# A change to a kernel

A Trainium2 kernel in Tile for eight cores. Each change is traced through the code before it is run; then its result is given, and at the end why.

## The inputs

From the reference program:

~~~python
D_MODEL = 1024
BATCH = 1
SEQ = 256
DEPTH = 2
HEAD_DIM = 64
H_A = 4
H_B = 4
H_C = 8
D_MIX = (H_A + H_B + H_C) * HEAD_DIM
IDX_HEADS = 8
IDX_DIM = 64
TOPK_MAX = 256
DILATIONS = ((128, 1), (512, 4), (2048, 16))
Q_BLOCK = 128
D_FF = 2816
N_MOD = 9
IN_COLS = 3 * D_MIX + IDX_HEADS * IDX_DIM + IDX_DIM + IDX_HEADS
EPS = 1e-6
kernel_name = 'hybrid_dsa_stickbreak_dilated_macaron_adaln'
_drawn_inputs = setup_float32
def setup_float32(seed: int = 0) -> dict:
    key = jax.random.key(0)
    ks = jax.random.split(key, 24)
    f32 = jnp.float32
    L, D = DEPTH, D_MODEL
    def nrm(k, shape, scale):
        return jax.random.normal(k, shape, f32) * scale
    def gain(k, shape):
        return 1.0 + 0.05 * jax.random.normal(k, shape, f32)
    return {
        'x': nrm(ks[0], (BATCH, SEQ, D), 1.0),
        'c': nrm(ks[1], (BATCH, D), 1.0),
        'w_ada': nrm(ks[2], (L, D, N_MOD * D), 0.5 * D ** -0.5),
        'b_ada': nrm(ks[3], (L, N_MOD * D), 0.02),
        'norm_ffn1': gain(ks[4], (L, D)),
        'w_gate1': nrm(ks[5], (L, D, D_FF), D ** -0.5),
        'w_up1': nrm(ks[6], (L, D, D_FF), D ** -0.5),
        'w_down1': nrm(ks[7], (L, D_FF, D), D_FF ** -0.5),
        'norm_mix': gain(ks[8], (L, D)),
        'w_in': nrm(ks[9], (L, D, IN_COLS), D ** -0.5),
        'qn_a': gain(ks[10], (L, HEAD_DIM)),
        'kn_a': gain(ks[11], (L, HEAD_DIM)),
        'qn_c': gain(ks[12], (L, HEAD_DIM)),
        'kn_c': gain(ks[13], (L, HEAD_DIM)),
        'g_out': gain(ks[14], (L, D_MIX)),
        'w_out': nrm(ks[15], (L, D_MIX, D), D_MIX ** -0.5),
        'norm_ffn2': gain(ks[16], (L, D)),
        'w_gate2': nrm(ks[17], (L, D, D_FF), D ** -0.5),
        'w_up2': nrm(ks[18], (L, D, D_FF), D ** -0.5),
        'w_down2': nrm(ks[19], (L, D_FF, D), D_FF ** -0.5),
    }
def setup_float32(seed=0):
    import zlib
    import numpy as np
    out = dict(_drawn_inputs(seed))
    spreads = {}
    factors = {'norm_ffn1': 3.479,
     'qn_a': 6.543,
     'kn_a': 7.548,
     'qn_c': 5.5,
     'kn_c': 6.939,
     'norm_ffn2': 4.286}
    for name, (base, spread) in spreads.items():
        noise = np.random.default_rng([zlib.crc32(name.encode()), seed]).standard_normal(out[name].shape)
        drawn = base * np.exp(spread * noise) if base else spread * noise
        out[name] = jnp.asarray(drawn.astype(out[name].dtype))
    for name, factor in factors.items():
        out[name] = (out[name] * factor).astype(out[name].dtype)
    return out
def setup_inputs():
    return {k: jnp.asarray(v).astype(jnp.bfloat16) for k, v in setup_float32(0).items()}
~~~

## The kernel

This version passes the check below. Parts that the changes do not touch are left out, as marked.

~~~python
import contextlib
import numpy as np
import concourse.bass as bass
from concourse import mybir
BF = mybir.dt.bfloat16
H16 = mybir.dt.float16
F32 = mybir.dt.float32
I32 = mybir.dt.int32
ALU = mybir.AluOpType
ACT = mybir.ActivationFunctionType
AX = mybir.AxisListType
GROUPS = [list(range(8))]
CORES = ("core_a", "core_b", "hbm")
NEG = -1.0e30
DEPTH = 4
EPS = 1e-6
MB = [(0, 128), (128, 128), (256, 96)]
def input_shard_spec():
    return {
        "x": (None, None, CORES),
        "c": (None, CORES),
        "w_ada": (None, CORES, None),
# ... lines 23 to 33 left out
def _consts():
# ... lines 35 to 37 left out
    T = np.arange(256)
# ... lines 39 to 49 left out
    def split(b):
        b = np.maximum(b, -60000.0)
        hi = b.astype(np.float16)
        return np.stack([hi, (b - hi.astype(np.float32)).astype(np.float16)], axis=-2)
    ba = np.zeros((8, 128, 256), np.float32)
    bc = np.zeros((8, 128, 384), np.float32)
    cnt = (dist <= 128) * 1 + (dist % 4 == 0) * 1 + (dist % 16 == 0) * 1
    cnt = np.where(causal, cnt, 0)
    lc = np.where(cnt > 0, np.log(np.maximum(cnt, 1)), NEG).astype(np.float32)
    for r in range(8):
# ... lines 60 to 62 left out
        full = np.where(cnt > 0, -sc[r] * dist, 0).astype(np.float32) + lc
        bc[r, :, 0:128] = full[0:128, 0:128]
        bc[r, :, 128:384] = full[128:256]
    c["biasa"] = split(ba)
    c["biasc"] = split(bc)
    mb = np.where(dist > 0, 0, -30000.0).astype(np.float16)[:, ::-1]
    c["maskb"] = np.ascontiguousarray(mb).reshape(2, 128, 256)
# ... lines 70 to 74 left out
def kernel(tc, ins, outs):
    ET = mybir.EngineType
    with tc.manual_schedule(engines={ET.PE, ET.DVE, ET.Activation, ET.SP}):
        _body(tc, ins, outs[0])
def _body(tc, ins, out):
    nc = tc.nc
    cn = {k: nc.inline_tensor(v, name="c_" + k) for k, v in _consts().items()}
    with contextlib.ExitStack() as es:
# ... lines 83 to 85 left out
        def mm_tile(shape, dt=F32, name="mm"):
            return ps.tile(shape, dt, name=name, tag="mm", bufs=6)
        def sm_tile(shape, dt=F32, name="sm"):
            return ps.tile(shape, dt, name=name, tag="sm", bufs=2)
        def tmp(shape, dt, name, bufs=1):
            return rot.tile(shape, dt, name=name, tag=name, bufs=bufs)
        def mm(*a, **k):
            return nc.tensor.matmul(*a, **k)
        SYNC = mybir.DependencyInfo(mybir.DependencyClass.Sync, mybir.DependencyReason.DATA)
        chain = []
        todo = []
        def start(dst, src, after=None):
            i = nc.sync.dma_start(out=dst, in_=src)
            if after is not None:
                tc.add_manual_dep(i.ins, after.ins.name, SYNC, reason="gate")
            if len(chain) >= DEPTH:
                tc.add_manual_dep(i.ins, chain[-DEPTH].ins.name, SYNC, reason="pace")
            chain.append(i)
        def dma(dst, src):
            todo.append((dst, src))
        def issue(n=None, after=None):
            n = len(todo) if n is None else n
            for dst, src in todo[:n]:
                start(dst, src, after)
            del todo[:n]
        rows = pool.tile([64, 128], BF, name="rows")
        nc.vector.memset(rows[:], 0.0)
        ada = {0: pool.tile([128, 9216], BF, name="ada0"), 1: None}
        def load_ada(l, m0, m1):
            dma(ada[l][:, m0 * 1024:m1 * 1024], ins["w_ada"][l][:, m0 * 1024:m1 * 1024])
        def load_const(name, shape, src, dt):
            t = pool.tile(shape, dt, name=name)
            dma(t[:], src)
            return t
        crow = pool.tile([1, 128], BF, name="crow")
        nc.sync.dma_start(out=crow[:], in_=ins["c"][:, :])
        scr = pool.tile([128, 1], F32, name="scr")
        scr2 = pool.tile([128, 1], F32, name="scr2")
        nc.vector.memset(scr[:], 1.0)
        one = pool.tile([1, 1], BF, name="one")
        nc.vector.memset(one[:], 1.0)
        def table(fn):
            nc.scalar.activation(scr2[:], scr[:], fn)
# ... lines 129 to 134 left out
        ident16 = pool.tile([128, 128], H16, name="ident16")
        identb = pool.tile([128, 128], BF, name="identb")
        identf = pool.tile([128, 128], F32, name="identf")
        nc.sync.dma_start(out=ident16[:], in_=cn["ident16"][:, :])
        x0 = pool.tile([128, 2, 128], BF, name="x0")
# ... lines 140 to 145 left out
        cond = pool.tile([128, 1], H16, name="cond")
        nc.scalar.activation(cond[:], pc_[:], ACT.Silu)
        nc.vector.tensor_copy(identb[:], ident16[:])
        def load_gu(l, i):
            r = []
            for n, nm in (("wg", "w_gate"), ("wu", "w_up")):
                t = pool.tile([128, 8, 352], BF, name=f"{n}{l}{i}", tag=n, bufs=2)
                s = ins[f"{nm}{i}"][l].rearrange("(j p) f -> p j f", p=128)
                for a in range(2):
                    dma(t[:, 4 * a:4 * a + 4], s[:, 4 * a:4 * a + 4])
                r.append(t)
            return r
        def load_down(l, i):
            d = pool.tile([128, 3, 1024], BF, name=f"wd{l}{i}", tag="wd", bufs=2)
            for b in range(2):
                dma(d[:, b, :], ins[f"w_down{i}"][l][b * 128:b * 128 + 128, :])
            dma(d[0:96, 2, :], ins[f"w_down{i}"][l][256:352, :])
            return d
        def alloc_in(l):
            return (pool.tile([128, 8, 648], BF, name=f"wi{l}"), pool.tile([128, 8, 512], BF, name=f"wh{l}"))
        def load_heads(l, cols):
            for dst, off, idx in cols:
                dma(win[l][1][:, :, dst:dst + 64], ins["w_in"][l][:, bass.ds(idx * 64 + off, 64)].rearrange("(j p) f -> p j f", p=128))
        def load_v(l):
            load_heads(l, ((256, 512, hd), (320, 1864, hd), (384, 3144, pid)))
        def load_in(l, part):
            w = ins["w_in"][l]
            ti, th = win[l]
            if part == 0:
                s = w[:, 768:1352].rearrange("(j p) f -> p j f", p=128)
                for a in range(4):
                    dma(ti[:, 2 * a:2 * a + 2, 0:512], s[:, 2 * a:2 * a + 2, 0:512])
                load_heads(l, ((448, 1352, hd),))
            else:
                dma(ti[:, :, 576:648], w[:, 1280:1352].rearrange("(j p) f -> p j f", p=128))
                dma(ti[:, :, 512:576], w[:, bass.ds(hd * 64 + 1608, 64)].rearrange("(j p) f -> p j f", p=128))
                load_heads(l, ((0, 0, hd), (64, 2120, pid), (128, 256, hd), (192, 2632, pid)))
        def load_out(l):
            t = pool.tile([128, 12, 128], BF, name=f"wo{l}")
            dma(t[0:64, 0:8], ins["w_out"][l][512:1024, :].rearrange("(k p) f -> p k f", p=64))
            dma(t[64:128, 0:8], ins["w_out"][l][0:512, :].rearrange("(k p) f -> p k f", p=64))
            dma(t[0:64, 8:12], ins["w_out"][l][0:256, :].rearrange("(k p) f -> p k f", p=64))
            return t
# ... lines 189 to 201 left out
        cst = pool.tile([128, 1], BF, name="cst")
        nc.vector.memset(cst[:], 1.0 / 1024)
        zlim = pool.tile([128, 2], F32, name="zlim")
        nc.vector.memset(zlim[:, 0:1], 640.0)
        nc.vector.memset(zlim[:, 1:2], 80.0)
        phalf = pool.tile([128, 8], F32, name="phalf")
        nc.vector.memset(phalf[:], -0.5)
        gsc = pool.tile([128, 3], F32, name="gsc")
        nc.vector.memset(gsc[:], 0.5)
        nc.vector.memset(gsc[:, 1:2], 1.0)
        cmean = pool.tile([128, 128], BF, name="cmean")
        nc.vector.memset(cmean[:], 1.0 / 128)
        wz = pool.tile([128, 512], H16, name="wz")
        nc.vector.memset(wz[:], 0.0)
        def warm(n):
            t = mm_tile([128, 512], name="warm")
            for i in range(n):
                mm(t[:], lhsT=ident16[:], rhs=wz[:], start=True, stop=True)
        def exchange(dst, src, stream, **kw):
            with tc.collective(replica_groups=GROUPS, shared_outs=[dst], sems=1, stream=stream) as cc:
                (recv,) = cc.sems
                inc = cc.remote_dma_broadcast_einops(dst, src, remote_sem=recv, **kw)
                cc.wait_inc(recv, inc, acquire=[dst])
        def gather(dst, src, stream):
            exchange(dst, src, stream, repeat="R p f -> S p R f")
        def a2a(dst, src, stream):
            exchange(dst, src, stream, rearrange="R p S f -> S p R f")
        md = {l: pool.tile([128, 9], F32, name=f"md{l}") for l in range(2)}
        gain = {l: pool.tile([128, 3], F32, name=f"gain{l}") for l in range(2)}
        gates = {l: pool.tile([128, 3], F32, name=f"gate{l}") for l in range(2)}
        mods_mm = []
        def mods_mms(l, ms, p, i0, i1):
            for i, m in enumerate(ms[i0:i1], i0):
                for b in range(8):
                    x = mm(p[:, i, b:b + 1], lhsT=ada[l][:, m * 1024 + b * 128:m * 1024 + b * 128 + 128], rhs=cond[:], start=True, stop=True)
            return x
        def mods_send(l, ms, name, p=None, i0=0):
            nm = len(ms)
            if p is None:
                p = sm_tile([128, nm, 8], name="pm" + name)
            mods_mm.append(mods_mms(l, ms, p, i0, nm))
            ms_ = pool.tile([128, 8, nm], F32, name="ms" + name)
            nc.scalar.copy(ms_[:], p[:].rearrange("p m b -> p b m"))
            mr = pool.tile([128, 8, nm], F32, name="mr" + name)
            a2a(mr[:], ms_[:], "M")
            return mr
        def mods_recv(l, mr, nm, name, spans):
            red = pool.tile([128, nm], F32, name="red" + name)
            first = nc.vector.tensor_reduce(out=red[:], in_=mr[:].rearrange("p r m -> p m r"), axis=AX.X, op=ALU.add)
            o = 0
            for a, b in spans:
                nc.vector.tensor_add(md[l][:, a:b], red[:, o:o + b - a], colt[:, l * 9 + a:l * 9 + b])
                o += b - a
            return first
        def gain_cols(l, s0, s1):
            nc.vector.scalar_tensor_tensor(out=gain[l][:, s0:s1], in0=md[l][:, 3 * s0 + 1:3 * s1 - 1:3], scalar=1.0,
                                           in1=colt[:, 18 + 2 * s0 + l:17 + 2 * s1 + l:2], op0=ALU.add, op1=ALU.mult)
        def gate_cols(l, s0, s1):
            nc.vector.tensor_mul(gates[l][:, s0:s1], md[l][:, 3 * s0 + 2:3 * s1:3], gsc[:, s0:s1])
        mra = mods_send(0, [0, 1], "a")
        issue(2, mods_mm[-1])
        PW = 132
        def col_pay():
            return tmp([128, PW], H16, "pay", 4)
        xT = [pool.tile([128, 128], F32, name=f"xT{h}") for h in range(2)]
# ... lines 267 to 271 left out
        colt = pool.tile([128, 32], F32, name="colt")
        sq0 = []
        for h in range(2):
            nc.vector.tensor_copy(xT[h][:], xp[:, h * 128:(h + 1) * 128])
            sq0.append(tmp([128, 128], BF, "sq", 2))
            nc.scalar.activation(sq0[h][:], xT[h][:], ACT.Square)
        nc.vector.tensor_copy(colt[:], rt[:])
        nc.vector.tensor_copy(identf[:], ident16[:])
        pay0 = [col_pay() for _ in range(2)]
        def x_pre(l, s):
            pay = col_pay()
            nc.gpsimd.tensor_copy(pay[:, 128:130], md[l][:, 3 * s:3 * s + 1].to_broadcast([128, 2]))
            return pay
        def x_first(l, s, h, pay):
            sq = tmp([128, 128], BF, "sq", 2)
            nc.scalar.activation(sq[:], xT[h][:], ACT.Square)
            nc.scalar.mul(pay[:, 0:128], xT[h][:], gain[l][:, s:s + 1])
            return pay, sq
        def x_send(ctx, h, rcv):
            pay, sq = ctx
            st = sm_tile([128, 1], name="st")
            mm(st[:], lhsT=sq[:], rhs=cst[:], start=True, stop=True)
            x = nc.vector.tensor_scalar(out=pay[:, 130:132].bitcast(F32), in0=st[:], scalar1=EPS / 8, scalar2=None, op0=ALU.add)
            gather(rcv[:, h].bitcast(I32), pay[:].bitcast(I32), "AB"[h])
            return x
        sh = {}
        def shift_cols(l):
            p = pool.tile([128, 2], H16, name=f"shp{l}")
            nc.vector.tensor_copy(p[:], md[l][:, 3:4].to_broadcast([128, 2]))
            sh[l] = pool.tile([128, 8, 2], H16, name=f"sh{l}")
            gather(sh[l][:].bitcast(I32), p[:].bitcast(I32), "M")
        def new_rcv(l, s):
            return pool.tile([128, 2, 8, PW], H16, name=f"rcv{l}{s}", tag=f"rcv{s}")
        def residual(p, l, s, h):
            nc.vector.scalar_tensor_tensor(out=xT[h][:], in0=p, scalar=gates[l][:, s:s + 1], in1=xT[h][:], op0=ALU.mult, op1=ALU.add)
        def ffn(l, i, s, rcv, nxt, prev, loads=(0, 0, 0, 0, 0), hook=None):
# ... lines 308 to 311 left out
            def r_first(h):
                ms = tmp([128, 1], F32, "msf", 2)
                nc.vector.tensor_reduce(out=ms[:], in_=rcv[:, h, :, 130:132].bitcast(F32).rearrange("p k c -> p c k"), axis=AX.X, op=ALU.add)
                rc = tmp([128, 1], F32, "rcf", 2)
                nc.gpsimd.tensor_tensor(out=rc[:], in0=ms[:], in1=phalf[:, 0:1], op=ALU.pow)
                return rc
            P, T, SG, BC = {}, {}, {}, {}
            def gu_mm(h, b, q):
                o, n = MB[b]
                m = 128 if h else 129
                P[h, b, q] = mm_tile([128, m], name="pgu")
                w = (wg, wu)[q]
                xs = [mm(P[h, b, q][0:n, :], lhsT=w[:, j, o:o + n], rhs=rcv[:, h, j, 0:m], start=(j == 0), stop=(j == 7)) for j in range(8)]
                return xs[0]
            def rbcast(h, rc):
                rp = sm_tile([128, 128], name="rp")
                mm(rp[:], lhsT=rc[:].to_broadcast([128, 128]), rhs=identf[:], start=True, stop=True)
                rb[h] = tmp([128, 128], F32, "rbf", 2)
                nc.scalar.copy(rb[h][:], rp[:])
            def g_evac(h, b):
                n = MB[b][1]
                p = P[h, b, 0]
                T[h, b] = t1 = tmp([128, 2, 128], F32, "t1", 3)
                SG[h, b] = sg = tmp([128, 128], F32, "sg", 3)
                if h == 0:
                    BC[b] = tmp([128, 2], F32, "bcol", 4)
                    nc.vector.tensor_copy(BC[b][0:n, 0:1], p[0:n, 128:129])
                nc.vector.tensor_mul(t1[0:n, 0, :], p[0:n, 0:128], rb[h][0:n, :])
                nc.scalar.activation(sg[0:n, :], t1[0:n, 0, :], ACT.Silu, bias=BC[b][0:n, 0:1])
            def u_evac(h, b):
                n = MB[b][1]
                p = P[h, b, 1]
                nc.vector.tensor_mul(T[h, b][0:n, 1, :], p[0:n, 0:128], rb[h][0:n, :])
                if h == 0:
                    nc.vector.tensor_copy(BC[b][0:n, 1:2], p[0:n, 128:129])
            def hidden(h, b):
                n = MB[b][1]
                nc.vector.scalar_tensor_tensor(out=hid[h][0:n, b, :], in0=T[h, b][0:n, 1, :], scalar=BC[b][0:n, 1:2],
                                               in1=SG[h, b][0:n, :], op0=ALU.add, op1=ALU.mult)
            def down(h):
                snd = tmp([128, 8, 128], H16, "snd", 2)
                p = [mm_tile([128, 2, 128], name="pd") for _ in range(4)]
                for b, (o, n) in enumerate(MB):
                    for r in range(8):
                        mm(p[r // 2][:, r % 2, :], lhsT=d[0:n, b, r * 128:(r + 1) * 128], rhs=hid[h][0:n, b, :],
                           start=(b == 0 and r % 2 == 0), stop=(b == 2), skip_group_check=True)
                for r in range(4):
                    x = (nc.scalar.copy if r % 2 else nc.vector.tensor_copy)(snd[:, 2 * r:2 * r + 2, :], p[r][:])
                issue(loads[2 + 2 * h], x)
                rs = pool.tile([128, 8, 128], H16, name=f"rs{l}{i}{h}", tag=f"rs{i}{h}")
                a2a(rs[:], snd[:], "AB"[h])
                return rs
            def finish(h, rs):
                if nxt is None:
                    def last():
                        po = mm_tile([128, 128], name="po")
                        mm(po[:], lhsT=xT[h][:], rhs=identf[:], start=True, stop=False)
                        for k in range(8):
                            mm(po[:], lhsT=rs[:, k, :], rhs=dgate[:], start=False, stop=(k == 7))
                        xo = tmp([128, 128], BF, "xo", 2)
                        nc.vector.tensor_copy(xo[:], po[:])
                        gather(fin[:, h], xo[:], "AB"[h])
                        nc.sync.dma_start(out=out[0, h * 128:(h + 1) * 128, :], in_=fin[:, h].rearrange("p r f -> p (r f)"))
                    return last, lambda: None
                nl, ns, nr = nxt
                box = []
                def a():
                    acc = mm_tile([128, 128], name="acc")
                    for k in range(8):
                        mm(acc[:], lhsT=ident16[:], rhs=rs[:, k, :], start=(k == 0), stop=(k == 7))
                    pay = x_pre(nl, ns)
                    residual(acc[:], l, s, h)
                    box.append(x_first(nl, ns, h, pay))
                def b():
                    return x_send(box[0], h, nr)
                return a, b
            rc = r_first(0)
            issue(loads[0], gu_mm(0, 0, 0))
            gu_mm(0, 0, 1)
            gu_mm(0, 1, 0)
            rbcast(0, rc)
            g_evac(0, 0)
            u_evac(0, 0)
            prev[0]()
            gu_mm(0, 2, 0)
            g_evac(0, 1)
            hidden(0, 0)
            gu_mm(0, 1, 1)
            issue(loads[1], prev[1]())
            u_evac(0, 1)
            g_evac(0, 2)
            hidden(0, 1)
            gu_mm(0, 2, 1)
            u_evac(0, 2)
            hidden(0, 2)
            if nxt is None:
                dgate = tmp([128, 128], H16, "dgate")
                nc.vector.tensor_scalar(out=dgate[:], in0=ident16[:], scalar1=gates[l][:, s:s + 1], scalar2=None, op0=ALU.mult)
            fA = finish(0, down(0))
            rc = r_first(1)
            post = hook() if hook else None
            gu_mm(1, 0, 0)
            gu_mm(1, 0, 1)
            gu_mm(1, 1, 0)
            rbcast(1, rc)
            if post:
                post()
            g_evac(1, 0)
            u_evac(1, 0)
            g_evac(1, 1)
            gu_mm(1, 2, 0)
            hidden(1, 0)
            fA[0]()
            gu_mm(1, 1, 1)
            u_evac(1, 1)
            g_evac(1, 2)
            hidden(1, 1)
            gu_mm(1, 2, 1)
            u_evac(1, 2)
            issue(loads[3], fA[1]())
            hidden(1, 2)
            end = finish(1, down(1))
            if i == 1:
                nc.scalar.preload_act_table_set("natural_log_exp_and_others")
            return end
        def diag(dst, n, col):
            nc.vector.tensor_scalar(out=dst, in0=ident16[0:n, 0:n], scalar1=col, scalar2=None, op0=ALU.mult)
        def rsqrt(dst, src, n):
            t = tmp([128, n], F32, "ln", 2)
            nc.scalar.activation(t[:], src, ACT.Ln)
            nc.scalar.activation(dst, t[:], ACT.Exp, scale=-0.5)
        def mix(l, rm, nxt, prev, loads, hook, hook2):
            ti, th = win[l]
            rm_st = rm[:, :, :, 130:132].bitcast(F32)
            ms, rc = [None, None], [None, None]
            rib = tmp([128, 256], H16, "rib")
            rbq = tmp([128, 256], F32, "rbq")
            msr = tmp([128, 256], BF, "msr")
            qsl = bass.ds(hf * 128, 128)
            hs = (slice(0, 128), slice(128, 256))
            def own(j):
                return rm[:, bass.ds(hf, 1), j, 0:128].rearrange("p o t -> p (o t)")
            def stats(h):
                ms[h] = tmp([128, 1], F32, "ms", 2)
                nc.vector.tensor_reduce(out=ms[h][:], in_=rm_st[:, h].rearrange("p k c -> p c k"), axis=AX.X, op=ALU.add)
            def spread(h):
                rp = sm_tile([128, 128], name="rp2")
                mm(rp[:], lhsT=ms[h][:].to_broadcast([128, 128]), rhs=identf[:], start=True, stop=True)
                ln = tmp([128, 128], F32, "lnm", 2)
                nc.scalar.activation(ln[:], rp[:], ACT.Ln)
                nc.scalar.activation(rib[:, hs[h]], ln[:], ACT.Exp, scale=0.5)
                nc.scalar.activation(rbq[:, hs[h]], ln[:], ACT.Exp, scale=-0.5)
                nc.scalar.mul(msr[:, hs[h]], rp[:], EPS)
            def col_rc(h):
                rc[h] = tmp([128, 1], F32, "rc", 2)
                rsqrt(rc[h][:], ms[h][:], 1)
            def proj_kk(h, n):
                p = mm_tile([128, n], name="pkk")
                for j in range(8):
                    x = mm(p[:], lhsT=ti[:, j, 512:640], rhs=rm[:, h, j, 0:n], start=(j == 0), stop=False, skip_group_check=True)
                    if h == 1 and j == 0:
                        issue(loads[1], x)
                return p
            def proj_qk(h, n):
                p = mm_tile([128, 2, n], name="pqk")
                for q in range(2):
                    for j in range(8):
                        mm(p[:, q, :], lhsT=th[:, j, q * 128:q * 128 + 128], rhs=rm[:, h, j, 0:n],
                           start=(q == 0 and j == 0), stop=False, skip_group_check=True)
                return p
            def proj_v(h):
                for j in range(8):
                    mm(pv[:, h, :], lhsT=rm[:, h, j, 0:128], rhs=th[:, j, 256:448], start=(h == 0 and j == 0), stop=False, skip_group_check=True)
                rank1(pv[:, h, :], rib[0:1, hs[h]], br[:, 0:192])
            def rank1(dst, lhsT, rhs):
                mm(dst, lhsT=lhsT, rhs=rhs, start=False, stop=True, skip_group_check=True)
            KK = tmp([128, 256], H16, "KK")
            ki2 = tmp([128, 256], H16, "ki2")
            QK = tmp([128, 2, 256], H16, "QK")
            Q1, K1 = QK[:, 0, :], QK[:, 1, :]
            V = tmp([128, 2, 192], H16, "V")
            def evac_kk(h, p):
                nc.vector.tensor_mul(KK[:, hs[h]], p[:, 0:128], rbq[:, hs[h]])
                nc.vector.tensor_mul(ki2[0:64, hs[h]], p[64:128, 0:128], rbq[64:128, hs[h]])
            def evac_v(h):
                nc.scalar.mul(V[:, h, :], pv[:, h, :], rc[h][:])
            def norm_sq(p):
                sqk = tmp([128, 2, 128], BF, "sqk", 2)
                nc.scalar.activation(sqk[:], p[:, :, 0:128], ACT.Square)
                return sqk
            def norm_rs(h, sqk):
                pn = sm_tile([128, 2, 128], name="pn")
                mm(pn[:], lhsT=blk[:], rhs=sqk[:], start=True, stop=False, skip_group_check=True)
                for q in range(2):
                    mm(pn[:, q, :], lhsT=cmean[:], rhs=msr[:, hs[h]], start=False, stop=True, skip_group_check=True)
                nb = tmp([128, 2, 128], F32, "nb", 2)
                nc.scalar.activation(nb[:], pn[:], ACT.Ln)
                nc.scalar.activation(nb[:], nb[:], ACT.Exp, scale=-0.5)
                return nb
            def norm_mul(h, p, nb):
                nc.vector.scalar_tensor_tensor(out=QK[:, 0, hs[h]], in0=p[:, 0, 0:128], scalar=gam[:, l:l + 1], in1=nb[:, 0, :], op0=ALU.mult, op1=ALU.mult)
                nc.vector.tensor_mul(QK[:, 1, hs[h]], p[:, 1, 0:128], nb[:, 1, :])
            kA = proj_kk(0, 129)
            stats(0)
            bc = tmp([128, 3], F32, "bck")
            nc.scalar.copy(bc[:, 0:1], kA[:, 128:129])
            spread(0)
            qA = proj_qk(0, 129)
            nc.scalar.copy(bc[:, 1:3], qA[:, :, 128])
            bd = tmp([128, 3, 128], H16, "bdk")
            for i in range(3):
                diag(bd[:, i, :], 128, bc[:, i:i + 1])
            QI = [(ti, b * 128, 128) for b in range(4)] + [(th, 448, 64)]
            bci = tmp([128, 5], F32, "bci")
            def shift_qi(i0, i1):
                pb = mm_tile([128, 5], name="pb")
                for i in range(i0, i1):
                    w, o, n = QI[i]
                    for j in range(8):
                        mm(pb[0:n, i:i + 1], lhsT=w[:, j, o:o + n], rhs=sh[l][:, j, 0:1], start=(i == i0 and j == 0), stop=(j == 7), skip_group_check=True)
                m = min(i1, 4)
                nc.scalar.copy(bci[:, i0:m], pb[:, i0:m])
                if i1 == 5:
                    nc.scalar.copy(bci[0:64, 4:5], pb[0:64, 4:5])
            prev[0]()
            rank1(kA[:, 0:128], bd[:, 0, :], rib[:, hs[0]])
            for q in range(2):
                rank1(qA[:, q, 0:128], bd[:, 1 + q, :], rib[:, hs[0]])
            warm(2)
            issue(loads[0], prev[1]())
            sqA = norm_sq(qA)
            shift_qi(0, 2)
            nbA = norm_rs(0, sqA)
            shift_qi(2, 5)
            evac_kk(0, kA)
            br = tmp([1, 200], H16, "brow")
            def row(w, o, n, d):
                pbr = mm_tile([1, n], name="pbr")
                for j in range(8):
                    mm(pbr[:], lhsT=sh[l][:, j, 0:1], rhs=w[:, j, o:o + n], start=(j == 0), stop=(j == 7))
                nc.scalar.copy(br[:, d:d + n], pbr[:])
            row(ti, 640, 8, 192)
            col_rc(0)
            if l:
                warm(1)
            stats(1)
            norm_mul(0, qA, nbA)
            kB = proj_kk(1, 128)
            bi = tmp([128, 5, 128], H16, "bdi")
            for i, (w, o, n) in enumerate(QI):
                diag(bi[0:n, i, 0:n], n, bci[0:n, i:i + 1])
            pqi = [mm_tile([128, 2, 128], name="pqi") for _ in range(2)]
            def proj_qi(b):
                for j in range(8):
                    mm(pqi[b // 2][:, b % 2, :], lhsT=ti[:, j, b * 128:b * 128 + 128], rhs=own(j), start=(b % 2 == 0 and j == 0), stop=False, skip_group_check=True)
            def bias_qi(b):
                rank1(pqi[b // 2][:, b % 2, :], bi[:, b, :], rib[:, qsl])
            spread(1)
            proj_qi(0)
            proj_qi(1)
            pwi = sm_tile([128, 8], name="pwi")
            for j in range(8):
                mm(pwi[:], lhsT=own(j), rhs=ti[:, j, 640:648], start=(j == 0), stop=False)
            mm(pwi[:], lhsT=rib[0:1, qsl], rhs=br[:, 192:200], start=False, stop=True)
            rank1(kB[:], bd[:, 0, :], rib[:, hs[1]])
            bias_qi(0)
            bias_qi(1)
            wsel = tmp([128, 8], F32, "wsel")
            nc.vector.tensor_copy(wsel[:], pwi[:])
            wdg = tmp([128, 8, 128], H16, "wdg")
            def wdiag(hh, eng):
                for h in hh:
                    eng.tensor_scalar(out=wdg[:, h, :], in0=ident16[:], scalar1=wsel[:, h:h + 1], scalar2=None, op0=ALU.mult)
            wdiag((5, 7), nc.gpsimd)
            wdiag((0, 2), nc.vector)
            evac_kk(1, kB)
            qi = tmp([128, 4, 128], H16, "qi")
            nc.scalar.copy(qi[:, 0:2], pqi[0][:])
            proj_qi(2)
            proj_qi(3)
            bias_qi(2)
            bias_qi(3)
            nc.scalar.copy(qi[:, 2:4], pqi[1][:])
            wdiag((1, 3, 4, 6), nc.vector)
            rl = tmp([128, 8, 256], H16, "rl")
            for gp in range(2):
                pr = [mm_tile([128, 2, 256], name="pr") for _ in range(2)]
                for g in range(2):
                    for q in range(2):
                        ksrc = (ki2 if q == 0 else KK)[64 * q:64 * q + 64, :]
                        mm(pr[q][:, g, :], lhsT=qi[64 * q:64 * q + 64, 2 * gp + g, :], rhs=ksrc, start=True, stop=True)
                nc.vector.tensor_scalar(out=rl[:, 4 * gp:4 * gp + 3:2, :], in0=pr[0][:], scalar1=0.0, scalar2=None, op0=ALU.max)
# ... lines 604 to 607 left out
            S = tmp([128, 256], F32, "S")
            nc.vector.tensor_add(S[:], psc[:], idxmask[:])
            qB = proj_qk(1, 128)
            for q in range(2):
                rank1(qB[:, q, :], bd[:, 1 + q, :], rib[:, hs[1]])
            sqB = norm_sq(qB)
            pqb = sm_tile([128, 128], name="pqb")
            for j in range(8):
                mm(pqb[0:64, :], lhsT=th[:, j, 448:512], rhs=own(j), start=(j == 0), stop=False)
            mm(pqb[0:64, :], lhsT=bi[0:64, 4, 0:64], rhs=rib[0:64, qsl], start=False, stop=True)
            row(th, 256, 192, 0)
            qbr = tmp([128, 128], F32, "qbr")
            nc.scalar.copy(qbr[0:64, :], pqb[0:64, :])
            qb = tmp([128, 128], H16, "qb")
            nc.gpsimd.tensor_tensor(out=qb[0:64, :], in0=qbr[0:64, :], in1=rbq[0:64, qsl], op=ALU.mult)
            def topk():
                wk = S
                for it in range(8):
                    m8 = tmp([128, 8], F32, "m8", 2)
                    nc.vector.max(out=m8[:], in_=wk[:])
                    yield m8
                    if it < 7:
                        nwk = tmp([128, 256], F32, "wk", 2)
                        nc.vector.match_replace(out=nwk[:], in_to_replace=m8[:], in_values=wk[:], imm_value=-3.0e38)
                        wk = nwk
                        yield None
            tk = topk()
            def step(n):
                r = None
                for _ in range(n):
                    r = next(tk)
                return r
            nbB = norm_rs(1, sqB)
            step(5)
            norm_mul(1, qB, nbB)
            pl = mm_tile([128, 384], name="pl")
            for i in range(2):
                mm(pl[:], lhsT=ident16[:], rhs=biasc[:, i, :], start=(i == 0), stop=False, skip_group_check=True)
            pa = mm_tile([128, 256], name="pa")
            for i in range(2):
                mm(pa[:], lhsT=ident16[:], rhs=biasa[:, i, :], start=(i == 0), stop=False, skip_group_check=True)
            pz = mm_tile([128, 256], name="pz")
            mm(pz[:], lhsT=ident16[:], rhs=maskb[:], start=True, stop=False)
            mm(pz[:], lhsT=qb[0:64, :], rhs=KK[0:64, ::-1], start=False, stop=True)
# ... lines 652 to 659 left out
            mm(pa[:], lhsT=Q1[0:64, qsl], rhs=K1[0:64, :], start=False, stop=True, skip_group_check=True)
            pv = mm_tile([128, 2, 192], name="pv")
            proj_v(0)
            proj_v(1)
# ... lines 664 to 670 left out
            QB = ((0, 128), (128, 256))
# ... lines 672 to 686 left out
            for q in range(2):
                diag(dg[:, q, :], 128, rls[:, q:q + 1])
            post = hook() if hook else warm(2)
            pay = tmp([128, 264], H16, "payo")
            nc.gpsimd.memset(pay[64:128, 128:256], 0.0)
            sqo = tmp([128, 64], F32, "sqo", 2)
            sto = tmp([128, 4], F32, "sto")
            pbt = mm_tile([128, 2, 128], H16, name="pbt")
            for b in range(2):
                nc.tensor.transpose(pbt[:, b, :], ab[:, b * 128:(b + 1) * 128], ident16[:])
            warm(2)
            ptb = tmp([128, 2, 128], H16, "ptb")
            nc.scalar.copy(ptb[:], pbt[:])
            pob = mm_tile([128, 192], name="pob")
            for b in range(2):
                mm(pob[64:128, 0:128], lhsT=V[:, b, 64:128], rhs=ptb[:, b, :], start=(b == 0), stop=(b == 1))
# ... lines 703 to 706 left out
            nc.scalar.activation(sqo[:], pobq[:], ACT.Square, scale=1.0 / 16, accum_out=sto[:, 2:3])
            pct = mm_tile([128, 3, 128], name="pct")
            mm(pct[:, 0, :], lhsT=pc[:, 0:128], rhs=dg[:, 0, :], start=True, stop=True)
            for b in range(2):
                mm(pct[:, 1 + b, :], lhsT=pc[:, 128 + b * 128:256 + b * 128], rhs=dg[:, 1, :], start=True, stop=True)
            warm(2)
            ptc = tmp([128, 3, 128], H16, "ptc")
            nc.scalar.copy(ptc[:], pct[:])
            poc = mm_tile([64, 256], name="poc")
            mm(poc[:, 0:128], lhsT=V[:, 0, 128:192], rhs=ptc[:, 0, :], start=True, stop=True)
            for b in range(2):
# ... lines 718 to 720 left out
            for b in range(2):
                mm(pocq[:, 1, :], lhsT=ptc[:, 1 + b, :], rhs=V[:, b, 128:192], start=(b == 0), stop=(b == 1))
            warm(4)
            nc.scalar.mul(pay[0:64, 0:256], poc[:], gcol[0:64, l:l + 1])
            sb2 = tmp([128, 2], F32, "sb2")
# ... lines 726 to 732 left out
            cqs = tmp([128, 2, 64], H16, "cqs")
            nc.scalar.copy(cqs[:], pocq[:])
            sqc = tmp([128, 64], F32, "sqc", 2)
            for h in range(2):
                nc.vector.tensor_tensor_reduce(out=sqc[:], in0=pocq[:, h, :], in1=cqs[:, h, :], scale=1.0 / 512, scalar=EPS / 8,
                                               op0=ALU.mult, op1=ALU.add, accum_out=pay[:, 256 + 2 * h:258 + 2 * h].bitcast(F32))
            oc = pool.tile([128, 8, 264], H16, name=f"oc{l}", tag="oc")
# ... lines 740 to 742 left out
            nc.vector.reciprocal(rls[:, 2:3], lsum[:, 2:3])
            pat = [mm_tile([128, 128], H16, name="pat") for _ in range(2)]
            for b in range(2):
                nc.tensor.transpose(pat[b][:], pac[:, b * 128:(b + 1) * 128], ident16[:])
# ... lines 747 to 750 left out
            nc.vector.tensor_copy(pta[0][:], pat[0][:])
            nc.scalar.copy(pta[1][:], pat[1][:])
            nc.vector.tensor_scalar(out=rls[:, 3:4], in0=rls[:, 2:3], scalar1=1.0 / 16, scalar2=None, op0=ALU.mult)
            rlbs = tmp([128, 64], F32, "rlbs")
            nc.scalar.copy(rlbs[:], rlb[:])
            poaq = sm_tile([128, 64], name="poaq")
            for b in range(2):
                mm(poaq[:], lhsT=pta[b][:], rhs=V[:, b, 0:64], start=(b == 0), stop=(b == 1))
            poa = mm_tile([128, 64], name="poa")
            for t in range(2):
                for b in range(2):
                    mm(poa[64 * t:64 * t + 64, :], lhsT=V[:, b, 0:64], rhs=pta[b][:, 64 * t:64 * t + 64], start=(b == 0), stop=(b == 1))
            pay2 = tmp([128, 68], H16, "pay2")
            nc.scalar.activation(sqo[:], poaq[:], ACT.Square, scale=rls[:, 3:4], accum_out=sto[:, 3:4])
            nc.vector.scalar_tensor_tensor(out=pay2[:, 0:64], in0=poa[:], scalar=gcol[:, 2 + l:3 + l], in1=rlbs[:], op0=ALU.mult, op1=ALU.mult)
            x = nc.vector.scalar_tensor_tensor(out=pay2[:, 64:68].bitcast(F32), in0=sto[:, 3:4].to_broadcast([128, 2]), scalar=EPS / 4,
                                           in1=hmask[:], op0=ALU.add, op1=ALU.mult)
            od = pool.tile([128, 8, 68], H16, name=f"od{l}", tag="od")
            gather(od[:].bitcast(I32), pay2[:].bitcast(I32), "B")
            issue(loads[2], x)
            warm(4)
            if post:
                post()
            so = tmp([128, 6], F32, "so")
            ro = tmp([128, 6], F32, "ro")
            y3 = [tmp([128, 3, 128], H16, "y3", 2) for _ in range(2)]
            pyc = [mm_tile([128, 128], name="pyc") for _ in range(2)]
            pyb = [mm_tile([128, 128], name="pyb") for _ in range(2)]
            pya = [mm_tile([128, 128], name="pya") for _ in range(2)]
            nc.vector.tensor_reduce(out=so[:, 0:4], in_=oc[:, :, 256:264].bitcast(F32).rearrange("p k c -> p c k"), axis=AX.X, op=ALU.add)
            rsqrt(ro[:, 0:4], so[:, 0:4], 4)
            def heads_cb(h):
                for k in range(8):
                    mm(pyc[h][:], lhsT=oc[0:64, k, hs[h]], rhs=wo[l][0:64, k, :], start=(k == 0), stop=(k == 7))
                    if k % 2 == 0:
                        mm(pyb[h][:], lhsT=oc[64:128, k + h, 0:128], rhs=wo[l][64:128, 4 + k // 2, :], start=(k == 0), stop=(k == 6))
            def heads_a(h):
                for kk in range(4):
                    for t in range(2):
                        w = wo[l][0:64, 8 + kk, :] if t == 0 else wo[l][64:128, kk, :]
                        x = mm(pya[h][64 * t:64 * t + 64, :], lhsT=od[64 * t:64 * t + 64, 2 * kk + h, 0:64], rhs=w, start=(kk == 0), stop=(kk == 3))
                return x
            pyt = [None, None]
            def join(h, gs):
                for g in gs:
                    mm(pyt[h][:], lhsT=y3[h][:, g, :], rhs=ident16[:], start=(g == 0), stop=(g == 2))
            def scale_c(h):
                nc.scalar.mul(y3[h][:, 0, :], pyc[h][:], ro[:, h:h + 1])
            def scale_b(h):
                nc.vector.tensor_scalar(out=y3[h][:, 1, :], in0=pyb[h][:], scalar1=ro[:, 2 + h:3 + h], scalar2=None, op0=ALU.mult)
            heads_cb(0)
            heads_cb(1)
            scale_b(0)
            scale_c(0)
            nc.vector.tensor_reduce(out=so[:, 4:6], in_=od[:, :, 64:68].bitcast(F32).rearrange("p k c -> p c k"), axis=AX.X, op=ALU.add)
            rsqrt(ro[:, 4:6], so[:, 4:6], 2)
            scale_b(1)
            scale_c(1)
            heads_a(0)
            heads_a(1)
            pays = [x_pre(nxt[0], nxt[1]) for _ in range(2)]
            nc.vector.tensor_scalar(out=y3[0][:, 2, :], in0=pya[0][:], scalar1=ro[:, 4:5], scalar2=None, op0=ALU.mult)
            nc.scalar.mul(y3[1][:, 2, :], pya[1][:], ro[:, 5:6])
            for h in range(2):
                pyt[h] = sm_tile([128, 128], name="pyt")
                join(h, (0, 1, 2))
            for h in range(2):
                residual(pyt[h][:], l, 1, h)
            ctx = [x_first(nxt[0], nxt[1], h, pays[h]) for h in range(2)]
            for h in range(2):
                x_send(ctx[h], h, nxt[2])
            table(ACT.Silu)
            if hook2:
                hook2()
                warm(1)
            else:
                warm(4)
        mods_recv(0, mra, 2, "a", ((0, 2),))
        gain_cols(0, 0, 1)
        rcv = new_rcv(0, 0)
        for h in range(2):
            nc.vector.tensor_scalar(out=pay0[h][:, 0:128], in0=xT[h][:], scalar1=gain[0][:, 0:1], scalar2=None, op0=ALU.mult)
            x = nc.vector.tensor_copy(pay0[h][:, 128:130], md[0][:, 0:1].to_broadcast([128, 2]))
            x = x_send((pay0[h], sq0[h]), h, rcv)
        issue(6, x)
        warm(6)
        fin = pool.tile([128, 2, 8, 128], BF, name="fin")
        nop = (lambda: None, lambda: None)
        gcol = pool.tile([128, 4], F32, name="gcol")
        gam = pool.tile([128, 2], F32, name="gam")
        for dst, off, idx in ((0, 512, pid), (64, 256, hd)):
            nc.scalar.dma_start(out=rows[32:34, dst:dst + 64], in_=ins["g_out"][:, bass.ds(idx * 64 + off, 64)])
        for dst in (0, 64):
            nc.scalar.dma_start(out=rows[34:36, dst:dst + 64], in_=ins["g_out"][:, bass.ds(hd * 64, 64)])
        for i, n in enumerate(("qn_a", "qn_c", "kn_a", "kn_c")):
            c0 = 64 * (i % 2)
            nc.scalar.dma_start(out=rows[36 + 2 * (i // 2):38 + 2 * (i // 2), c0:c0 + 64], in_=ins[n][:, :])
        def hook0():
            mrb = mods_send(0, [2, 3, 4], "b")
            rt2 = sm_tile([128, 32], BF, name="rt2")
            nc.tensor.transpose(rt2[:], rows[32:64, :], identb[32:64, 32:64])
            def post():
                nc.vector.tensor_copy(gcol[:], rt2[:, 0:4])
                colt2 = tmp([128, 4], F32, "colt2")
                nc.vector.tensor_copy(colt2[:], rt2[:, 4:8])
                nc.vector.scalar_tensor_tensor(out=gam[:], in0=colt2[:, 0:2], scalar=0.125, in1=colt2[:, 2:4], op0=ALU.mult, op1=ALU.mult)
                mods_recv(0, mrb, 3, "b", ((2, 5),))
                shift_cols(0)
                gain_cols(0, 1, 2)
                gate_cols(0, 0, 1)
            return post
        def hook0b():
            mrd = mods_send(0, [5, 6, 7, 8], "d")
            def post():
                mods_recv(0, mrd, 4, "d", ((5, 9),))
                gain_cols(0, 2, 3)
                gate_cols(0, 1, 3)
            return post
        mrc = []
        def hook1a():
            mrc.append(mods_send(1, range(9), "c"))
        def hook1():
            mods_recv(1, mrc[0], 9, "c", ((0, 9),))
            shift_cols(1)
            gain_cols(1, 0, 3)
            gate_cols(1, 0, 3)
        end = nop
        for l in range(2):
            rm = new_rcv(l, 1)
            end = ffn(l, 1, 0, rcv, (l, 1, rm), end, (0, 0, 7, 0, 3) if l == 0 else (3, 2, 3, 1, 0), hook0 if l == 0 else None)
            if l == 0:
                load_ada(0, 5, 7)
                hmask = load_const("hmask", [128, 2], cn["hmask"][bass.ds(pid, 1)].rearrange("o p f -> (o p) f"), F32)
                idxmask = load_const("idxmask", [128, 256], cn["idxmask"][bass.ds(hf, 1)].rearrange("o p f -> (o p) f"), F32)
                load_ada(0, 7, 9)
                maskb = load_const("maskb", [128, 256], cn["maskb"][bass.ds(hf, 1)].rearrange("o p f -> (o p) f"), H16)
                biasc = load_const("biasc", [128, 2, 384], cn["biasc"][bass.ds(pid, 1)].rearrange("o p s f -> (o p) s f"), H16)
                biasa = load_const("biasa", [128, 2, 256], cn["biasa"][bass.ds(pid, 1)].rearrange("o p s f -> (o p) s f"), H16)
                ada[1] = pool.tile([128, 9216], BF, name="ada1")
                for m in range(0, 9, 2):
                    load_ada(1, m, min(m + 2, 9))
                wo[0] = load_out(0)
                gu[0, 2] = load_gu(0, 2)
                n1 = len(todo) - 12
                wd[0, 2] = load_down(0, 2)
                gu[1, 1] = load_gu(1, 1)
                wd[1, 1] = load_down(1, 1)
                win[1] = alloc_in(1)
                load_in(1, 1)
                load_in(1, 0)
                load_v(1)
                wo[1] = load_out(1)
            else:
                gu[1, 2] = load_gu(1, 2)
                wd[1, 2] = load_down(1, 2)
                n1 = None
            rcv2 = new_rcv(l, 2)
            mix(l, rm, (l, 2, rcv2), end, (10, n1, 5) if l == 0 else (0, None, 0), hook0b if l == 0 else None, hook1a if l == 0 else None)
            if l == 0:
                rcv = new_rcv(1, 0)
                end = ffn(0, 2, 2, rcv2, (1, 0, rcv), nop, (3, 1, 4, 1, 0), hook1)
            else:
                end = ffn(1, 2, 2, rcv2, None, nop)
                end[0]()
~~~

## The check

Each version is built for the chip and then run in the instruction-level simulator with its race detector on. The run must end, and the outputs must be finite and agree with the reference within bounds. A version can fail by a data race, a semaphore race, a deadlock, NaN or inf, wrong values, a read of memory that it has not written, or a refusal by the build. The simulator fills memory that was never written with NaN and refuses most reads of bytes that still belong to an earlier tile. Tile gives a tile its slot at its first write; tiles of one tag take their slots in the order in which the code first writes them, while other ready work may be reordered; a deadlock over slots is found when the kernel is built.

## Change 1, to the kernel above

~~~diff
--- before.py
+++ after.py
@@ -429,10 +429,10 @@
             gu_mm(1, 2, 1)
             u_evac(1, 2)
             issue(loads[3], fA[1]())
+            if i == 1:
+                nc.scalar.preload_act_table_set("natural_log_exp_and_others")
             hidden(1, 2)
             end = finish(1, down(1))
-            if i == 1:
-                nc.scalar.preload_act_table_set("natural_log_exp_and_others")
             return end
         def diag(dst, n, col):
             nc.vector.tensor_scalar(out=dst, in0=ident16[0:n, 0:n], scalar1=col, scalar2=None, op0=ALU.mult)
@@ -511,16 +511,6 @@
             def norm_mul(h, p, nb):
                 nc.vector.scalar_tensor_tensor(out=QK[:, 0, hs[h]], in0=p[:, 0, 0:128], scalar=gam[:, l:l + 1], in1=nb[:, 0, :], op0=ALU.mult, op1=ALU.mult)
                 nc.vector.tensor_mul(QK[:, 1, hs[h]], p[:, 1, 0:128], nb[:, 1, :])
-            kA = proj_kk(0, 129)
-            stats(0)
-            bc = tmp([128, 3], F32, "bck")
-            nc.scalar.copy(bc[:, 0:1], kA[:, 128:129])
-            spread(0)
-            qA = proj_qk(0, 129)
-            nc.scalar.copy(bc[:, 1:3], qA[:, :, 128])
-            bd = tmp([128, 3, 128], H16, "bdk")
-            for i in range(3):
-                diag(bd[:, i, :], 128, bc[:, i:i + 1])
             QI = [(ti, b * 128, 128) for b in range(4)] + [(th, 448, 64)]
             bci = tmp([128, 5], F32, "bci")
             def shift_qi(i0, i1):
@@ -533,14 +523,30 @@
                 nc.scalar.copy(bci[:, i0:m], pb[:, i0:m])
                 if i1 == 5:
                     nc.scalar.copy(bci[0:64, 4:5], pb[0:64, 4:5])
+            if l:
+                shift_qi(0, 2)
+            kA = proj_kk(0, 129)
+            stats(0)
+            bc = tmp([128, 3], F32, "bck")
+            nc.scalar.copy(bc[:, 0:1], kA[:, 128:129])
+            spread(0)
+            qA = proj_qk(0, 129)
+            nc.scalar.copy(bc[:, 1:3], qA[:, :, 128])
+            bd = tmp([128, 3, 128], H16, "bdk")
+            diag(bd[:, 0, :], 128, bc[:, 0:1])
             prev[0]()
             rank1(kA[:, 0:128], bd[:, 0, :], rib[:, hs[0]])
             for q in range(2):
-                rank1(qA[:, q, 0:128], bd[:, 1 + q, :], rib[:, hs[0]])
+                diag(bd[:, 1 + q, :], 128, bc[:, 1 + q:2 + q])
             warm(2)
             issue(loads[0], prev[1]())
+            for q in range(2):
+                rank1(qA[:, q, 0:128], bd[:, 1 + q, :], rib[:, hs[0]])
             sqA = norm_sq(qA)
-            shift_qi(0, 2)
+            if l:
+                warm(1)
+            else:
+                shift_qi(0, 2)
             nbA = norm_rs(0, sqA)
             shift_qi(2, 5)
             evac_kk(0, kA)
@@ -816,13 +822,14 @@
                 join(h, (0, 1, 2))
             for h in range(2):
                 residual(pyt[h][:], l, 1, h)
+            if hook2:
+                hook2[0]()
             ctx = [x_first(nxt[0], nxt[1], h, pays[h]) for h in range(2)]
             for h in range(2):
                 x_send(ctx[h], h, nxt[2])
             table(ACT.Silu)
             if hook2:
-                hook2()
-                warm(1)
+                hook2[1]()
             else:
                 warm(4)
         mods_recv(0, mra, 2, "a", ((0, 2),))
@@ -867,8 +874,12 @@
                 gate_cols(0, 1, 3)
             return post
         mrc = []
+        pmc = []
         def hook1a():
-            mrc.append(mods_send(1, range(9), "c"))
+            pmc.append(mm_tile([128, 9, 8], name="pmc"))
+            mods_mms(1, range(9), pmc[0], 0, 5)
+        def hook1b():
+            mrc.append(mods_send(1, range(9), "c", pmc[0], 5))
         def hook1():
             mods_recv(1, mrc[0], 9, "c", ((0, 9),))
             shift_cols(1)
@@ -877,7 +888,7 @@
         end = nop
         for l in range(2):
             rm = new_rcv(l, 1)
-            end = ffn(l, 1, 0, rcv, (l, 1, rm), end, (0, 0, 7, 0, 3) if l == 0 else (3, 2, 3, 1, 0), hook0 if l == 0 else None)
+            end = ffn(l, 1, 0, rcv, (l, 1, rm), end, (0, 0, 7, 0, 3) if l == 0 else (3, 2, 4, 1, 0), hook0 if l == 0 else None)
             if l == 0:
                 load_ada(0, 5, 7)
                 hmask = load_const("hmask", [128, 2], cn["hmask"][bass.ds(pid, 1)].rearrange("o p f -> (o p) f"), F32)
@@ -905,7 +916,7 @@
                 wd[1, 2] = load_down(1, 2)
                 n1 = None
             rcv2 = new_rcv(l, 2)
-            mix(l, rm, (l, 2, rcv2), end, (10, n1, 5) if l == 0 else (0, None, 0), hook0b if l == 0 else None, hook1a if l == 0 else None)
+            mix(l, rm, (l, 2, rcv2), end, (10, n1, 4) if l == 0 else (0, None, 0), hook0b if l == 0 else None, (hook1a, hook1b) if l == 0 else None)
             if l == 0:
                 rcv = new_rcv(1, 0)
                 end = ffn(0, 2, 2, rcv2, (1, 0, rcv), nop, (3, 1, 4, 1, 0), hook1)
~~~

### Trace

1. The diff, hunk by hunk.
 - `ffn` end: the `natural_log_exp_and_others` preload moves ahead of `hidden(1, 2)` and `down(1)`. ScalarE order only.
 - `mix` start: the `kA`/`qA` block moves below `shift_qi`. For `l == 1`, `shift_qi(0, 2)` runs first: one `mm` tile `pb`, and `bci[:, 0:2]`.
 - `bd[:, 1:3]` diags and the two `qA` rank1 calls move after `prev[0]()` and `prev[1]()`. At `l == 1` a `warm(1)` takes the old place of `shift_qi(0, 2)`.
 - `mix` end: `hook2` becomes a pair. The first half runs before `x_first`, the second after `table`; `warm(1)` is dropped.
 - `hook1a`/`hook1b`: `pmc` is an `mm` tile `[128, 9, 8]`; modulations 0..4 come first, 5..8 later.
 - Load counts: `ffn(1,1)` third count 3 to 4, `mix(0)` third count 5 to 4.

2. Preload. Following it on ScalarE are `nc.scalar.copy` in `down(1)`, then the next `mix` with Copy, Square, Ln and Exp. The last Silu is in `g_evac(1, 2)`, ahead of the preload in the code, and Activation is listed in `manual_schedule`. `hidden` is VectorE. The Trainium skill's ScalarE page says copy is filler in every set, so `down(1)` gets right values under the new set. Closed.

3. Load counts: does a read now precede the trace of its DMA? Let R be what is left in `todo` when the `l == 0` appends begin. Up to `n1` the appends are 1+1+1+1+3 = 7, then 5 for `ada1`, 3 for `wo[0]`, 4 for `gu[0,2]`: 19. So `n1` = R+7. `mix(0)` issues 10, then R+7, leaving 2 of the R+19: both halves of `wu` for (0,2).

4. The 27 later entries: 1-3 `wd02`, 4-7 `gu11`, 8-10 `wd11`, 11-16 `load_in(1,1)`, 17-21 `load_in(1,0)`, 22-24 `load_v`, 25-27 `load_out`. The new third count 4 issues both `wu` halves and entries 1, 2. `ffn(0,2)` with (3,1,4,1,0) issues 3-5, then 6, then 7-10, then 11. `ffn(1,1)` with (3,2,4,1,0) issues 12-14, 15-16, 17-20, 21. Before the change the sums were 3+9+9 = 21; now 2+9+10 = 21.

5. First reads against this. Entry 3, `d[0:96, 2, :]` of (0,2), is traced by `issue(loads[0], gu_mm(0, 0, 0))`, and first read in `down(0)`, later. `gu11` ends at entry 7, traced in `ffn(0,2)` `down(0)`, before `ffn(1,1)`. `wd11` likewise. The `ti` columns 0:512 of layer 1 (17-20) are traced in `ffn(1,1)` `down(0)`, and `th` 448:512 (21) before its end. Thus every byte read by the early `shift_qi(0, 2)`, `ti[:, j, 0:256]`, has its writer in the code first. `load_v`, entries 22-24, still goes in `issue(loads[1], x)` at `proj_kk(1, ...)`, with count None, before `proj_v`.

6. Can a gate close a cycle? Entry 3 waits for the first matmul of `gu_mm(0,0,0)` in `ffn(0,2)`, which needs `gu02`, all traced earlier in the SP order. Entries 17-20 wait for the last evacuation of `down(0)` in `ffn(1,1)`, which needs `wd11`, entries 8-10, earlier too. Pacing looks only four DMAs back. The `wg`, `wu` and `wd` slots (2 each) are first written in the same FIFO order; `gu11` and `wd11` displace the (0,1) tiles, whose readers ended with `ffn(0,1)`. No cycle. (Part of `ffn` is left out; the tiles it binds follow its printed uses.)

7. Early `shift_qi(0, 2)`: are its other operands ready? `sh[1]` is made by `shift_cols(1)` in `hook1`, called within `ffn(0, 2)`. `bci` and `QI` are assigned above the definition. `bci` has one slot; the layer 0 readers, the `bi` diags, lie far earlier. `pb` columns 0 and 1: start is set at i=0, j=0 only, clearing the bank's bits, so column 1's first matmul overwrites and the rest add. The second call has its own tile and starts at i=2, and copies 2:4 and `[0:64, 4:5]`. All five columns are written before `bi` reads them. At `l == 0` both calls still run. Fine.

8. Does the `mm` tag with six slots jam in `mix(1)`? Order: pb, kA, qA, acc, warm, warm, pb, pbr, warm, kB. pb is freed by its copy before kA. When the second pb comes: live are kA, qA, perhaps acc and two warms, at most five; a sixth slot is there. pbr comes after `evac_kk(0, kA)` in the code. The later warm precedes `norm_mul(0, qA, nbA)`, so strict rotation would matter: the ninth tile would want qA's slot. The old order kA, qA, acc, warm, pb, pb, pbr, warm put its eighth on the second, qA too, also before `norm_mul`, and that version builds; slots come from the free ones, as the scheduler's free pool has it. acc, both warms and pb have all their readers or writers earlier in the code, so a slot frees. `sm` use does not grow there.

9. `bd` and the delayed rank1. `bd[:, 0, :]` is written before `rank1(kA...)`; `bd[:, 1]`, `bd[:, 2]` before the `qA` rank1 pair, which still precedes `norm_sq(qA)`. Column 128 of `qA` is copied to `bc` before. `prev[1]()` between uses an `st` tile of `sm`, in another bank, so its start does not clear `qA` bits; warm has its own bank as well. `rib[:, hs[0]]` comes from `spread(0)`. `stop=True` on the rank1 is unmoved relative to the readers.

10. `pmc`. `mods_mms(1, range(9), pmc[0], 0, 5)` writes i=0..4, m=0..4; `mods_send(..., pmc[0], 5)` skips allocation and runs i=5..8, m=5..8. Each matmul is start and stop on one column. Does a later start destroy columns 0..4? The Trainium skill's PSUM page says `first_mm` clears bits, not data, so the data stay. The copy reads 9×8 columns, all written. 72 fp32 are 288 bytes, within a bank. The slot: the six pyc/pyb/pya tiles all have their readers before `hook2[0]()`; `x_first` and `x_send` take only `sm`. The copy frees `pmc` before `ffn(0, 2)`.

11. `ada[1]` was issued within the first R+17 entries, none gated on anything after `hook1a`, so PE does not block behind a DMA that needs the `st` matmul. The M exchange of "c" still follows the A and B sends. `hook1` reads `mrc[0]`, set by `hook1b` in `mix(0)`. At `l == 1` `hook2` is None and takes `warm(4)`. The dropped warm feeds nothing.

12. Weighing: no fault was found. The riskiest new access is the early read of `ti[:, j, 0:256]` in layer 1; the count `(3, 2, 4, 1, 0)` restores the 21 entries and closes it. A residual doubt is slot pressure in `mm`, answered in step 8. The forecast is a pass.

Verdict before the run: it passes the check (chance of passing: 90 in 100).

### Result

The version passed the check.

## Why change 1 passed

A near version read memory that it had not written, or went out of bounds:

~~~text
concourse.bass_interp.WorkerFailure: Worker process crashed during simulation: 1 (exit code 1), 2 (exit code 1), 3 (exit code 1), 4 (exit code 1), 5 (exit code 1), 6 (exit code 1), 7 (exit code 1), 8 (exit code 1)
Worker 1 raised RuntimeError: Attempt to read data for sbuf tensor wh1_609 (id: 99) accessed memory that's uninitialized
(The other workers' errors are in this exception's `raised`, and on stderr.)
~~~

From that version to this one (the hunks that bear on the fault; 3 others are left out):

~~~diff
--- before.py
+++ after.py
@@ -883,5 +889,5 @@
         for l in range(2):
             rm = new_rcv(l, 1)
-            end = ffn(l, 1, 0, rcv, (l, 1, rm), end, (0, 0, 7, 0, 3) if l == 0 else (3, 2, 3, 1, 0), hook0 if l == 0 else None)
+            end = ffn(l, 1, 0, rcv, (l, 1, rm), end, (0, 0, 7, 0, 3) if l == 0 else (3, 2, 4, 1, 0), hook0 if l == 0 else None)
             if l == 0:
                 load_ada(0, 5, 7)
~~~

The rule comes from the code: `dma` only appends to `todo`, and `issue` pops from the front, so a load exists only once its turn is counted out. The place most easily broken is `mix(1)`, whose `shift_qi(2, 5)` at i=4 reads `th` columns 448:512 before `issue(loads[1], x)` at `proj_kk(1, 128)` flushes the rest.

Of the 27 entries appended after `gu[0, 2]`, that load is the 21st: 3 + 4 + 3 + 6 + 4, then `load_heads(l, ((448, 1352, hd),))`. `mix(0)` now issues 4 at its third count: two `wu` halves and entries 1 and 2. `ffn(0, 2)` issues 3+1+4+1 = 9, reaching 11. `ffn(1, 1)` with `(3, 2, 4, 1, 0)` issues 10, reaching 21, the last in `issue(loads[3], fA[1]())`.

The `mix` call is not among the differing lines that bear on the fault, so the near version already had the smaller count there; it kept `(3, 2, 3, 1, 0)` and reached 20. Its message, uninitialized memory in `wh1_609`, fits: `wh1` is the `th` tile of layer 1, and of its loads then missing, entries 21 to 24, entry 21 is the only one whose bytes are read before `issue(loads[1], x)` flushes the rest. The message does not name the reading instruction; that matmul is likely. The three other hunks between the versions are not printed; they are described above only as not bearing on the fault.

On a chip. No chip run of this version is shown, and a pass in the simulator leaves that open.

The trace in hindsight. The forecast was right. Steps 3 to 5 decided it: recounted, R+19, n1 = R+7, two left over, 27 later entries and the total of 21 all hold, and step 5 places `th` 448:512 (21) before the end of `ffn(1, 1)`.

Step 12 is false where it says the count closes "the early read of `ti[:, j, 0:256]`": with the old 3, entries 17 to 20, the `ti` loads, are still issued before `mix(1)`. The count protects entry 21, `th` 448:512, read by `shift_qi(2, 5)`.

Step 1 is wrong in one detail: the diags of `bd[:, 1:3]` move after `prev[0]()` but stay ahead of `prev[1]()`; only the two `qA` rank1 calls follow both. Nothing in the verdict turns on it.

Step 8 rested on how the builder hands out free slots; the pass settles that no `mm` deadlock arises. Step 6 leaned on the printed part of `ffn`.

To carry over. When a change lowers one count of a shared FIFO of deferred loads, recount the running total up to every later first read, and check that another count restores it before the entry at the boundary is read.
